# A change to a kernel

A Trainium2 kernel in raw Bass. Each change is traced through the code before it is run; then its result is given, and at the end why.

## The inputs

From the reference program:

~~~python
D_MODEL = 2048
BATCH = 1
SEQ = 256
DEPTH = 1
CHUNK = 64
N_MIXERS = 2
N_RWKV = (DEPTH + N_MIXERS - 1) // N_MIXERS
N_MAMBA = DEPTH // N_MIXERS
RWKV_HEAD = 64
RWKV_HEADS = D_MODEL // RWKV_HEAD
LORA_DECAY = 96
LORA_ICLR = 96
LORA_VALUE = 64
LORA_GATE = 256
GN_EPS = 64e-5
SSM_INNER = 2 * D_MODEL
SSM_HEAD = 64
SSM_HEADS = SSM_INNER // SSM_HEAD
SSM_GROUPS = 8
SSM_HPG = SSM_HEADS // SSM_GROUPS
SSM_STATE = 128
SSM_CONV = 4
SSM_BC = SSM_GROUPS * SSM_STATE
SSM_CONV_DIM = SSM_INNER + 2 * SSM_BC
SSM_PROJ = SSM_INNER + SSM_CONV_DIM + SSM_HEADS
FFN_HIDDEN = 5504
FFN_CONV = 3
RMS_EPS = 1e-6
N_MOD = 6
PLE_DIM = 256
ATTN_WIDTH = D_MODEL // 2
CONV_WIDTH = D_MODEL - ATTN_WIDTH
HEAD_DIM = 64
N_Q_HEADS = ATTN_WIDTH // HEAD_DIM
N_KV_HEADS = 4
GQA_GROUP = N_Q_HEADS // N_KV_HEADS
KV_WIDTH = N_KV_HEADS * HEAD_DIM
WINDOW = 128
BLOCK = 128
ROT_DIM = HEAD_DIM // 4
ROPE_THETA = 500000.0
CONV_K = 3
CONV_GROUPS = 16
EPS = 1e-6
NEG_INF = -1e30
def setup_inputs(seed=0):
    out = dict(first_inputs(seed))
    for name, value in second_inputs(seed + 1).items():
        if name != "x":
            out[name + "_2"] = value
    return out
def setup_inputs(seed=0):
    import zlib
    import numpy as np
    out = dict(_drawn_inputs(seed))
    spreads = {}
    factors = {'rwkv_w1': 4.282,
     'rwkv_w2': 4.278,
     'rwkv_a0': 3.441,
     'rwkv_ln_b': 8.0,
     'ffn_conv_b': 8.0,
     'norm_gain_2': 4.23,
     'q_norm_gain_2': 200.0,
     'k_norm_gain_2': 200.0,
     'attn_sinks_2': 64.0,
     'ple_gate_norm_gain_2': 198.5,
     'b_ple_gate_2': 200.0,
     'ple_norm_gain_2': 200.0,
     'w_ple_gate_2': 2.954}
    for name, (base, spread) in spreads.items():
        noise = np.random.default_rng([zlib.crc32(name.encode()), seed]).standard_normal(out[name].shape)
        drawn = base * np.exp(spread * noise) if base else spread * noise
        out[name] = jnp.asarray(drawn.astype(out[name].dtype))
    for name, factor in factors.items():
        out[name] = (out[name] * factor).astype(out[name].dtype)
    return out
~~~

## The kernel

This version passes the check below. Parts that the changes do not touch are left out, as marked.

~~~python
from contextlib import ExitStack
import numpy as np
import concourse.bass as bass
from concourse import mybir
F32 = mybir.dt.float32
F32R = mybir.dt.float32r
ACT = mybir.ActivationFunctionType
ALU = mybir.AluOpType
AX_X = mybir.AxisListType.X
D = 2048
S = 256
P = 128
NT = D // P
TT = S // P
CH = 64
NCH = S // CH
HD = 64
NH = D // HD
LORA = 96
FF = 5504
FT = FF // P
RING = 4
BANKS = 4
E05 = float(np.exp(-0.5))
RMS_EPS, GN_EPS, NEG = 1e-6, 64e-5, -1e30
ROT, THETA, WINDOW = 16, 500000.0, 128
QH, KVH = 16, 4
PHASES = [("w1", 1, 1, 1, 0), ("w2", 1, NT, NT, 0), ("a1", 1, 1, 1, 0), ("a2", 1, NT, NT, 0), ("g1", 2, 2, 2, 0),
# ... lines 29 to 32 left out
UNIT, TILE, STEP, HALF = {}, {}, {}, {}
HALF_STEPS = []
# ... lines 35 to 39 left out
WB = 4
PARAM_COLS = [("ada_b", 96), ("ada_t", 96), ("n_mix_pre", NT), ("n_mix_post", NT), ("n_ffn_pre", NT),
# ... lines 42 to 45 left out
CONST_COLS = [("ident", P), ("gmask", P), ("smask", S), ("blk2", 2), ("cen", P), ("ones", 1),
              ("eps", 2), ("cos", S), ("sin", S), ("perm", P), ("amask", 3 * P)]
def columns(cols):
    at, n = {}, 0
    for name, w in cols:
        at[name] = (n, n + w)
        n += w
    return at, n
PCOL, NPARAM = columns(PARAM_COLS)
CCOL, NCONST = columns(CONST_COLS)
def constants():
    c = np.zeros((P, NCONST), np.float32)
    put = lambda name, a: c.__setitem__((slice(0, a.shape[0]), slice(*CCOL[name])), a)
    i, j = np.arange(P)[:, None], np.arange(P)[None, :]
    put("ident", (i == j).astype(np.float32))
    s, t = i % CH, j % CH
    put("gmask", np.where(j < CH, s < t, s <= t).astype(np.float32))
    put("smask", np.broadcast_to((np.arange(S) % CH != 0).astype(np.float32), (P, S)))
    put("blk2", (i // HD == np.arange(2)[None, :]).astype(np.float32))
    put("cen", (i == j) - (i // HD == j // HD).astype(np.float32) / np.float32(HD))
    put("ones", np.ones((P, 1), np.float32))
    put("eps", np.broadcast_to(np.array([RMS_EPS, GN_EPS], np.float32), (P, 2)))
    half = ROT // 2
    inv = np.power(np.float32(THETA), -np.arange(half, dtype=np.float32) * np.float32(2.0) / np.float32(ROT))
    ang = np.arange(S, dtype=np.float32)[None, :] * inv.astype(np.float32)[:, None]
    cos, sin, perm = np.ones((HD, S), np.float32), np.zeros((HD, S), np.float32), np.zeros((P, P), np.float32)
    cos[:half] = cos[half:ROT] = np.cos(ang)
    sin[:half] = sin[half:ROT] = np.sin(ang)
    for b in (0, HD):
        for d in range(half):
            perm[b + half + d, b + d] = -1.0
            perm[b + d, b + half + d] = 1.0
    put("cos", np.concatenate([cos, cos]))
    put("sin", np.concatenate([sin, sin]))
    put("perm", perm)
    diag, prev = np.where(i >= j, 0.0, NEG), np.where(i + P - j < WINDOW, 0.0, NEG)
    put("amask", np.concatenate([diag, prev, diag], axis=1).astype(np.float32))
    return c
class Chain:
    def __init__(self, eng, sem):
        self.eng, self.sem, self.n, self.it, self.per = eng, sem, 0, None, 0
    def add(self, ins):
        self.n += 1
        ins.then_inc(self.sem, 1)
    def __call__(self, ins):
        self.add(ins)
        self.sync()
    def sync(self):
        self.eng.wait_ge(self.sem, self.n if self.it is None else self.it * self.per + self.n)
    def loop(self, n, per):
        with self.eng.Fori(0, n) as it:
            self.it, self.per, start = it, per, self.n
            yield it
            assert self.n - start == per, (self.n - start, per)
        self.it, self.n = None, start + n * per
def build(nc, t, out, stage=99, dbg=None):
    with ExitStack() as ctx:
        def sb(name, shape):
            return ctx.enter_context(nc.sbuf_tensor(name, shape, F32))
        def sem(name):
            return ctx.enter_context(nc.semaphore(name))
        def param(name, i=None, n=1):
            a, b = PCOL[name]
            return prm[:, a:b] if i is None else prm[:, a + i:a + i + n]
        def param_at(name, off, i):
            return prm[:, bass.ds(PCOL[name][0] + off + i, 1)]
        def const(name):
            return cst[:, slice(*CCOL[name])]
        ring = sb("ring", [P, RING, 2048])
        prm = sb("prm", [P, NPARAM])
        cst = sb("cst", [P, NCONST])
        mod = sb("mod", [P, 96])
        omu = sb("omu", [P, 6 * NT])
        sc1 = sb("sc1", [P, NT])
        sums = sb("sums", [P, 4])
        oka = sb("oka", [P, NT])
        nmax = sb("nmax", [P, 2 * QH])
        den = sb("den", [P, 2 * QH])
        esink = sb("esink", [P, 2 * QH])
        rt = sb("rt", [P, 64])
        rs = sb("rs", [P, 64])
        bon = sb("bon", [P, 64])
        uw = sb("uw", [P, S])
        sg = sb("sg", [P, 2, S])
        px = sb("px", [P, 4 * NCH, CH + 1])
        pend = sb("pend", [P, NT, NCH])
        tmp = sb("tmp", [P, 1024])
        base = nc.sbuf_base
        def place(name, kib, shape, dt=F32):
            return nc.alloc_sbuf_tensor_at(name, shape, dt, offset=base + int(kib * 1024))
        mixb = place("mixb", 0, [P, NT, S])
        cum = place("cum", 16, [P, NT, S])
        bk_t = place("bk", 32, [P, 8192])
        ar_t = place("ar", 64, [P, 8192])
        zb = place("zb", 96, [P, 4096])
        cb = place("cb", 112, [P, D])
        h = place("h", 120, [P, NT, S])
        mixa = place("mixa", 136, [P, NT, S])
        xlo = place("xlo", 0, [P, NT, S], F32R)
        xhi = place("xhi", 16, [P, NT, S], F32R)
        whi = place("whi", 32, [P, WB, 1024], F32R)
        wlo = place("wlo", 48, [P, WB, 1024], F32R)
        yhi = place("yhi", 64, [P, NT, S], F32R)
        ylo = place("ylo", 80, [P, NT, S], F32R)
        hidhi = place("hidhi", 64, [P, FT, S], F32R)
        hidlo = place("hidlo", 64 + FT, [P, FT, S], F32R)
        prob = place("prob", 64, [P, QH, 3 * P])
        qk = place("qk", 88, [P, 10, S])
        qsq = place("qsq", 98, [P, 10, S])
        cvhi = place("cvhi", 88, [P, 8, S], F32R)
        cvlo = place("cvlo", 96, [P, 8, S], F32R)
        avhi = place("avhi", 104, [P, 8, S], F32R)
        avlo = place("avlo", 112, [P, 8, S], F32R)
        sga = place("sga", 120, [P, 8, S])
        vtok = place("vtok", 128, [P, 2, S])
        ptr = place("ptr", 130, [P, 2, 3 * P])
        ee = place("ee", 64, [P, NT, S])
        esq = place("esq", 80, [P, NT, S])
        ps = ctx.enter_context(nc.psum_tensor("ps", [P, 8, 512], F32))
        ld_c = sem("ld_c")
        ld_par = sem("ld_par")
        ld_x = sem("ld_x")
        ld_p = sem("ld_p")
        e_rdy = sem("e_rdy")
        e_fin = sem("e_fin")
        sprd = sem("sprd")
        gate_e = sem("gate_e")
        ld_ada = [[sem(f"ld_ada{q}_{j}") for j in range(4)] for q in range(3)]
        landed = [sem(f"landed{j}") for j in range(RING)]
        pe_step = sem("pe_step")
        tile_free = sem("tile_free")
        ada_used = sem("ada_used")
        mod_rdy = sem("mod_rdy")
        silu_c = sem("silu_c")
        dve_own = sem("dve_own")
        mix_a = sem("mix_a")
        mix_b = sem("mix_b")
        h_rdy = sem("h_rdy")
        xn_rdy = sem("xn_rdy")
        rms_sq = [sem(f"rms_sq{k}") for k in range(7)]
        rms_sum = sem("rms_sum")
        rms_root = sem("rms_root")
        rms_rec = sem("rms_rec")
        rms_bc = sem("rms_bc")
        lora_act = sem("lora_act")
        cum_rdy = sem("cum_rdy")
        hs_sum = sem("hs_sum")
        hs_max = sem("hs_max")
        hs_root = sem("hs_root")
        hs_rec = sem("hs_rec")
        hs_bc = sem("hs_bc")
        hs_used = sem("hs_used")
        pw_rdy = sem("pw_rdy")
        kf_rdy = sem("kf_rdy")
        bk_rdy = sem("bk_rdy")
        gab_mm = sem("gab_mm")
        gab_rdy = sem("gab_rdy")
        gab_tr = sem("gab_tr")
        pair_rdy = sem("pair_rdy")
        inv_rdy = sem("inv_rdy")
        rexp = sem("rexp")
        ar_rdy = sem("ar_rdy")
        c_g, e_g = sem("c_g"), sem("e_g")
        c_v, e_v = sem("c_v"), sem("e_v")
        c_bk, e_bk = sem("c_bk"), sem("e_bk")
        c_tt, e_tt = sem("c_tt"), sem("e_tt")
        c_r, e_r = sem("c_r"), sem("e_r")
        c_u, e_u = sem("c_u"), sem("e_u")
        c_y, e_y = sem("c_y"), sem("e_y")
        c_s, e_s = sem("c_s"), sem("e_s")
        bonp = sem("bonp")
        bon_sum = sem("bon_sum")
        bon_cp = sem("bon_cp")
        cen_mm = sem("cen_mm")
        cen_ev = sem("cen_ev")
        gn_bc = sem("gn_bc")
        gn_m1 = sem("gn_m1")
        gn_ln = sem("gn_ln")
        x_done = sem("x_done")
        cv_act = sem("cv_act")
        cv_silu = sem("cv_silu")
        hid_rdy = sem("hid_rdy")
        st_out = sem("st_out")
        w_hi = sem("w_hi")
        w_lo = sem("w_lo")
        y_hi = sem("y_hi")
        y_lo = sem("y_lo")
        x_hi = sem("x_hi")
        x_lo = sem("x_lo")
        x_spill = sem("x_spill")
        x_back = sem("x_back")
        cv_hi = sem("cv_hi")
        cz = sem("cz")
        at = {n: sem("at_" + n) for n in ("sum", "root", "rec", "bc", "nrm", "cp", "rot", "qk", "sc", "sce",
                                          "max", "exp", "es", "pr", "tr", "tre", "pv", "gs", "cc")}
        block = ctx.enter_context(nc.Block())
        bk_f, ar_f = bk_t[:], ar_t[:]
        bk = bk_f.rearrange("p (i c a t) -> p i c a t", i=NT, c=NCH, a=2)
        ar = ar_f.rearrange("p (i c a t) -> p i c a t", i=NT, c=NCH, a=2)
        bkv = bk_f.rearrange("p (n a t) -> p n a t", a=2, t=CH)
        arv = ar_f.rearrange("p (n a t) -> p n a t", a=2, t=CH)
        yc = h
        xr = mixa
        ada4 = bk_f.rearrange("p (s n) -> p s n", s=4)
        ada2 = zb[:].rearrange("p (s n) -> p s n", s=2)
        pt = sg
        gs = mixb[:].rearrange("p i s -> p (i s)").rearrange("p (n t) -> p n t", t=P)
        flat_h = h[:].rearrange("p i s -> p (i s)")
        bkt = flat_h[:, 0:2048].rearrange("p (i m) -> p i m", m=P)
        tt_ = flat_h[0:CH, 2048:4096].rearrange("p (n t) -> p n t", t=CH)
        flat_c = cum[:].rearrange("p i s -> p (i s)")
        rr = flat_c[0:CH, 0:2048]
        uv = flat_c[:, 2048:4096]
        pair = zb[:].rearrange("p (t s) -> p t s", s=CH)
        st = tmp[:].rearrange("p (i v) -> p i v", v=HD)
        gab = mixb[0:CH].rearrange("p i s -> p (i s)").rearrange("p (n t) -> p n t", t=CH // 2)
        gab4 = gab.rearrange("p (c i e) t -> p c i e t", c=NCH, e=2)
        gs4 = gs.rearrange("p (i e) t -> p i e t", e=2)
        def split64(a):
            return a.rearrange("p (c t) -> p c t", t=CH)
        def bk_tile(i, a):
            return bkv[:, bass.ds(i * NCH, NCH), a, :]
        def ar_tile(i, a):
            return arv[:, bass.ds(i * NCH, NCH), a, :]
        MIX = {"r": 0, "k": 1, "v": 2, "w": 3, "a": 4, "g": 5}
        MIX_BUF = {"w": mixa, "a": mixb, "g": mixa, "k": mixb, "r": mixa, "v": mixb}
        ADA_PARTS = [(0, 32, 4), (32, 64, 2), (64, 96, 2)]
        def ada_slot(part, j):
            return (ada4 if part == 0 else ada2)[:, j, :]
        @block.sync
        def _(sp):
            sp.dma_start(cb[:], t["c"]).then_inc(ld_c, 16)
            sp.dma_start(cst[:], t["const"]).then_inc(ld_par, 16)
            sp.dma_start(prm[:], t["param"]).then_inc(ld_par, 16)
            sp.dma_start(mixa[:].rearrange("p i s -> p (i s)"), t["x"]).then_inc(ld_x, 16)
            def load(u, src, width, it=None, parts=P):
                sp.dma_start(ring[0:parts, u % RING, 0:width], src).then_inc(landed[u % RING], 16)
            released = {}
            for name, nu, _, ns, split in PHASES:
                for k in range(nu):
                    released[UNIT[name] + k] = (w_lo, HALF[name] + 2 * k + 2) if split else \
                        (pe_step, STEP[name] + (k + 1) * ns // nu)
            def stream(name, src, n, split=True):
                b = UNIT[name]
                rounds = n // RING
                for k in range(RING):
                    sp.wait_ge(*released[b + k - RING])
                    load(b + k, src[k], 2048)
                if rounds > 1:
                    with sp.Fori(1, rounds) as it:
                        for k in range(RING):
                            if split:
                                sp.wait_ge(w_lo, it * (2 * RING) + (HALF[name] + 2 * (k - RING) + 2))
                            else:
                                sp.wait_ge(pe_step, it * RING + (STEP[name] + k + 1 - RING))
                            load(b + k, src[bass.ds(it * RING + k, 1)].rearrange("o p n -> (o p) n"), 2048)
                for k in range(rounds * RING, n):
                    sp.wait_ge(*released[b + k - RING])
                    load(b + k, src[k], 2048)
            def few(name, srcs, parts=P):
                b = UNIT[name]
                for k, src in enumerate(srcs):
                    if b + k >= RING:
                        sp.wait_ge(*released[b + k - RING])
                    load(b + k, src, src.shape[1], parts=parts)
            few("w1", [t["w1"]])
            few("w2", [t["w2"]], LORA)
            few("a1", [t["a1"]])
            few("a2", [t["a2"]], LORA)
            few("g1", [t["g1"][k] for k in range(2)])
            stream("k", t["wk"], NT, False)
            stream("r", t["wr"], NT, False)
            stream("v", t["wv"], NT, False)
            few("g2", [t["g2"][k] for k in range(2)])
            stream("wo", t["wo"], NT)
            stream("fi", t["fi"], 2 * FT)
            b = UNIT["fo"]
            for r in range(2):
                def body(it):
                    for k in range(12):
                        if r == 0:
                            sp.wait_ge(*released[b + k - RING])
                        else:
                            sp.wait_ge(w_lo, it * 24 + (HALF["fo"] + 2 * (k - RING) + 2))
                        lo = 2048 * (k % 3)
                        w = min(2048, FT * P - lo)
                        src = t["fo"][k // 3] if r == 0 else \
                            t["fo"][bass.ds(it * 4 + k // 3, 1)].rearrange("o p n -> (o p) n")
                        load(b + k, src[:, lo:lo + w], w)
                if r == 0:
                    body(0)
                else:
                    with sp.Fori(1, NT // 4) as it:
                        body(it)
            sp.wait_ge(pe_step, STEP["wo"])
# ... lines 341 to 353 left out
        def _(pool):
            def ada(part):
                lo, hi, n = ADA_PARTS[part]
                def load(j, it):
                    src = t["ada"][lo + j] if it is None else \
                        t["ada"][bass.ds(it * n + (lo + j), 1)].rearrange("o p n -> (o p) n")
                    pool.dma_start(ada_slot(part, j), src).then_inc(ld_ada[part][j], 16)
                for j in range(n):
                    load(j, None)
                with pool.Fori(1, (hi - lo) // n) as it:
                    for j in range(n):
                        pool.wait_ge(ada_used, it * n + (lo + j + 1 - n))
                        load(j, it)
            ada(0)
# ... lines 368 to 376 left out
        def _(pe):
            mm = nc.tensor.matmul
            ident = const("ident")
            def rms(k, sq, phase=None):
# ... lines 381 to 390 left out
                for tt in range(TT):
                    m = mm(ps[:, 7, S + tt * P:S + tt * P + P], rs[:, tt:tt + 1].to_broadcast([P, P]), ident,
                           start=True, stop=True)
                m.then_inc(rms_bc, 1)
            def unit_in(u, it=None, rounds=1):
                v = 16 * (u // RING + 1)
                pe.wait_ge(landed[u % RING], v if it is None else it * (16 * rounds) + v)
            def bank_free(tile, it=None, per=BANKS):
                if tile >= BANKS:
                    pe.wait_ge(tile_free, tile + 1 - BANKS if it is None else it * per + (tile + 1 - BANKS))
            def k_tiles(w, act, bank, n=NT, m=P):
                for k in range(n):
                    last = mm(ps[0:m, bank, 0:S], w[:, k * m:(k + 1) * m], act[:, k, :],
                              start=k == 0, stop=k == n - 1)
                return last
            def project(name, act, n, first=0):
                u0, t0 = UNIT[name], TILE[name]
                def one(k, it):
                    unit_in(u0 + k, it)
                    bank_free(t0 + k, it)
                    k_tiles(ring[:, (u0 + k) % RING], act, (t0 + k) % BANKS).then_inc(pe_step, 1)
                for k in range(first, -(-first // 4) * 4):
                    one(k, None)
                with pe.Fori(-(-first // 4), n // 4) as it:
                    for k in range(4):
                        one(k, it)
            def half_in(name, j, it=None, rounds=1):
                v = HALF[name] + j + 1
                pe.wait_ge(w_lo, v if it is None else it * (8 * rounds) + v)
                return (HALF[name] + j) % WB
            def split_tiles(slot, n, xh, xl, k0, bank, first, last):
                for k in range(n):
                    w_h, w_l = whi[:, slot, k * P:(k + 1) * P], wlo[:, slot, k * P:(k + 1) * P]
                    mm(ps[:, bank, 0:S], w_h, xh(k0 + k), start=first and k == 0, stop=False)
                    mm(ps[:, bank, 0:S], w_h, xl(k0 + k), start=False, stop=False)
                    m = mm(ps[:, bank, 0:S], w_l, xh(k0 + k), start=False, stop=last and k == n - 1)
                return m
            def tiles_of(a, b=None):
                return lambda k: a[:, k, :] if b is None or k < 8 else b[:, k - 8, :]
            def project_split(name, xh, xl, n):
                def one(k, it):
                    bank_free(TILE[name] + k, it)
                    for x in range(2):
                        slot = half_in(name, 2 * k + x, it)
                        split_tiles(slot, 8, xh, xl, 8 * x, (TILE[name] + k) % BANKS, x == 0, x == 1).then_inc(pe_step, 1)
                if n >= 8:
                    with pe.Fori(0, n // 4) as it:
                        for k in range(4):
                            one(k, it)
                for k in range(n // 4 * 4 if n >= 8 else 0, n):
                    one(k, None)
            def lora_out(name, width, kt, act, per_unit):
                for k in range(NT):
                    u = UNIT[name] + k // per_unit
                    if k % per_unit == 0:
                        unit_in(u)
                    bank_free(TILE[name] + k)
                    w = ring[0:width, u % RING].rearrange("p (q m) -> p q m", q=kt)
                    o = (k % per_unit) * P
                    for q in range(kt):
                        m = mm(ps[:, (TILE[name] + k) % BANKS, 0:S], w[:, q, o:o + P], act[q],
                               start=q == 0, stop=q == kt - 1)
                    m.then_inc(pe_step, 1)
            def head_sums(src, bank):
                for i in range(NT):
                    for tt in range(TT):
                        m = mm(ps[:, bank, tt * NH + 2 * i:tt * NH + 2 * i + 2], src(i, tt), const("blk2"),
                               start=True, stop=True)
                return m
            def head_spread(val, i, bank, col):
                for tt in range(TT):
                    m = spread_pair(val, tt * NH + 2 * i, bank, col + tt * P)
                return m
            def spread_pair(val, at_col, bank, col):
                for e in range(2):
                    m = mm(ps[e * HD:(e + 1) * HD, bank, col:col + P],
                           val[:, at_col + e:at_col + e + 1].to_broadcast([P, HD]), ident, start=True, stop=True)
                return m
            pe.wait_ge(ld_par, 32)
# ... lines 470 to 506 left out
            HC = CH // 2
            pe.wait_ge(bk_rdy, 4)
            pe.wait_ge(hs_used, 8)
            for half in range(2):
                for g in range(8):
# ... lines 512 to 516 left out
                    for n in range(16):
                        c, i, b = g // 2, n, HD * (g % 2)
                        m = mm(ps[0:CH, 4 + g % 4, n * HC:(n + 1) * HC], bk[b:b + HD, i, c, 0, :],
                               ar[b:b + HD, i, c, 0, half * HC:(half + 1) * HC], start=True, stop=True)
                    m.then_inc(gab_mm, 1)
                pe.wait_ge(gab_rdy, 8 * half + 8)
# ... lines 523 to 533 left out
            for c in range(NCH):
# ... lines 535 to 560 left out
                for k in range(CH):
                    m = nc.tensor.transpose(ps[0:CH, k // 16, (k % 16) * NH:(k % 16 + 1) * NH],
                                            pair[ro:ro + NH, k, :], ident[ro:ro + NH, ro:ro + NH])
                m.then_inc(c_tt, 1)
                pe.wait_ge(e_bk, c + 1)
                def r_at(hh):
                    n = hh % 2 * NT + hh // 2
                    return ps[0:CH, 4 + n // 8, (n % 8) * HD:(n % 8 + 1) * HD]
# ... lines 569 to 642 left out
            with pe.Fori(0, NT // 4) as it:
                for k in range(4):
                    bank_free(TILE["fo"] + k, it)
                    for x in range(6):
                        slot = half_in("fo", 6 * k + x, it, 3)
                        split_tiles(slot, min(8, FT - 8 * x), tiles_of(hidhi), tiles_of(hidlo), 8 * x,
                                    (TILE["fo"] + k) % BANKS, x == 0, x == 5).then_inc(pe_step, 1)
            rms(3, mixb, "fo")
# ... lines 651 to 699 left out
            def pv(n):
                i, b = n // 2, HD * (n % 2)
                kv = (2 * (i // 4) + n % 2) * HD
                pe.wait_ge(at["tre"], n + 1)
                if n % 2 == 0 and i >= 2:
                    pe.wait_ge(at["gs"], i - 1)
                o = ps[b:b + HD, 6 + i % 2]
                p = ptr[:, n % 2]
                mm(o[:, 0:P], vtok[:, 0, kv:kv + HD], p[:, 0:P], start=True, stop=True)
                mm(o[:, P:S], vtok[:, 0, kv:kv + HD], p[:, P:2 * P], start=True, stop=False)
                mm(o[:, P:S], vtok[:, 1, kv:kv + HD], p[:, 2 * P:3 * P], start=False, stop=True).then_inc(at["pv"], 1)
# ... lines 711 to 731 left out
        def _(act):
            A = nc.scalar.activation
            def at_tile(buf, i):
                return buf[:, bass.ds(i, 1), :].rearrange("p o s -> p (o s)")
            def bank(t):
                return ps[:, t % BANKS, 0:S]
            def squares(k, src, waits=None, base=0):
                for q in range(4):
                    if waits is not None:
                        act.wait_ge(waits, base + 4 * (q + 1))
                    A(mixb[:, 4 * q:4 * q + 4, :], src[:, 4 * q:4 * q + 4, :], ACT.Square).then_inc(rms_sq[k], 1)
            def root(k):
                act.wait_ge(rms_sum, k + 1)
                A(rt[:, 0:TT], ps[:, 7, 0:TT], ACT.Sqrt, scale=1.0 / D, bias=const("eps")[:, 0:1]).then_inc(rms_root, 1)
            def modulate(dst, r, piece, scale, bias):
                with act.Fori(0, 4) as it:
                    act.wait_ge(xn_rdy, it + (4 * piece + 1))
                    for k in range(4):
                        i = it * 4 + k
                        src = mixa if r == 0 else dst
                        b = bias(i) if bias else 0.0
                        A(at_tile(dst, i), at_tile(src, i), ACT.Identity, scale=scale(i), bias=b).then_inc(h_rdy, 1)
                act.wait_ge(h_rdy, NT * (r + 1))
            def mix(name):
                m = MIX[name]
                with act.Fori(0, NT) as it:
                    A(at_tile(MIX_BUF[name], it), at_tile(h, it), ACT.Identity,
                      scale=omu[:, bass.ds(it + m * NT, 1)]).then_inc(mix_a, 1)
            phase = {p[0]: p for p in PHASES}
            def hi_part(name, j, it=None, rounds=1):
                u = UNIT[name] + j
                v = 16 * (u // RING + 1)
                act.wait_ge(landed[u % RING], v if it is None else it * (16 * rounds) + v)
                n = 2048 if name != "fo" or j % 3 < 2 else (FT - 32) * P
                for x in range(2):
                    hf = HALF[name] + 2 * j + x
                    if hf >= WB:
                        v = STEP[name] + 2 * j + x - WB + 1
                        act.wait_ge(pe_step, HALF_STEPS[hf - WB] if it is None else it * (8 * rounds) + v)
                    m = min(1024, n - 1024 * x)
                    A(whi[:, hf % WB, 0:m], ring[:, u % RING, 1024 * x:1024 * x + m], ACT.Copy).then_inc(w_hi, 1)
            def evac(name, n, ops, after=None):
                _, nu, nt, ns, split = phase[name]
                s0, t0, q, per = STEP[name], TILE[name], ns // nt, nu // nt
                def one(k, it, last=False):
                    if split:
                        for j in range(per * k + 1, per * (k + 1) + 1):
                            if not (last and j == per * (k + 1)):
                                hi_part(name, j, it, per)
                            elif after:
                                hi_part(after, 0)
                    act.wait_ge(pe_step, s0 + q * (k + 1) if it is None else it * (4 * q) + (s0 + q * (k + 1)))
                    ops(k if it is None else it * 4 + k, bank(t0 + k)).then_inc(tile_free, 1)
# ... lines 785 to 793 left out
            def split_x(k, src, wait, base):
                for q in range(4):
                    act.wait_ge(wait, base + 4 * (q + 1))
                    A(xhi[:, 4 * q:4 * q + 4, :], src[:, 4 * q:4 * q + 4, :], ACT.Copy).then_inc(x_hi, 1)
# ... lines 798 to 823 left out
            def key_ops(i, b):
                A(bk_tile(i, 1), split64(b), ACT.Copy)
                A(ar_tile(i, 0), split64(b), ACT.Identity, scale=param_at("k_k", 0, i))
                return A(ar_tile(i, 1), split64(b), ACT.Square, scale=param_at("k_k", 0, i))
# ... lines 828 to 832 left out
            def r_tile(k, it=None):
                act.wait_ge(pe_step, STEP["r"] + k + 1 if it is None else it * 4 + (STEP["r"] + k + 1))
                i = k if it is None else it * 4 + k
                A(ar_tile(i, 1), split64(bank(TILE["r"] + k)), ACT.Copy).then_inc(tile_free, 1)
# ... lines 837 to 850 left out
            for half in range(2):
                for g in range(4):
                    act.wait_ge(gab_tr, 4 * half + g + 1)
                    A(pair[:, 32 * half + 8 * g:32 * half + 8 * g + 8, :].rearrange("p t s -> p (t s)"),
                      ps[:, 4 + g, :], ACT.Copy).then_inc(pair_rdy, 1)
            mix("v")
# ... lines 857 to 881 left out
            for q in range(8):
                act.wait_ge(gn_m1, 2 * q + 2)
                for e in range(2):
                    i = 2 * q + e
                    A(yc[:, i, :], yc[:, i, :], ACT.Identity, scale=param("ln_w", i), bias=param("ln_b", i)).then_inc(gn_ln, 1)
            def raw_and_square(dst, sq=mixb):
                def ops(i, b):
                    A(at_tile(dst, i), b, ACT.Copy)
                    return A(at_tile(sq, i), b, ACT.Square)
                return ops
# ... lines 892 to 935 left out
            def k_ops(i, b):
                A(qk[:, i, :], b, ACT.Identity, scale=param("kg"))
                return A(qsq[:, i, :], b, ACT.Square)
# ... lines 939 to 945 left out
            def q_ops(i, b):
                A(at_tile(qk, i + 2), b, ACT.Identity, scale=param("qg"))
                return A(at_tile(qsq, i + 2), b, ACT.Square)
# ... lines 949 to 963 left out
                def reach(sem, per, v):
                    act.wait_ge(sem, i * per + v)
                def split(k):
                    if k < 4 or it is not None:
                        hi_part("zc", k if it is not None else 4 * i + k, it)
                    else:
                        hi_part("zo", 0)
# ... lines 971 to 1010 left out
            def gate_tile(k, it, last=False):
                if not last:
                    hi_part("pg", k + 1, it)
                act.wait_ge(pe_step, s0 + 2 * k + 2 if it is None else it * 8 + (s0 + 2 * k + 2))
                v = 2 * NT + k - 3
                act.wait_ge(x_done, v if it is None else it * 4 + v)
                A(tmp[:, (k % 4) * S:(k % 4 + 1) * S], bank(t0 + k), ACT.Sigmoid,
                  bias=param_at("b_gate", 0, k if it is None else it * 4 + k)).then_inc(tile_free, 1)
# ... lines 1019 to 1024 left out
        def _(dve):
            V = nc.vector
            own = Chain(dve, dve_own)
            def at_tile(buf, i):
                return buf[:, bass.ds(i, 1), :].rearrange("p o s -> p (o s)")
            def ada(part):
                lo, hi, n = ADA_PARTS[part]
                for it in own.loop((hi - lo) // n, 1):
                    for j in range(n):
                        dve.wait_ge(ld_ada[part][j], it * 16 + 16)
                        w = ada_slot(part, j)
                        V.tensor_tensor_reduce(out=w, in0=w, in1=cb[:], scale=1.0, scalar=0.0, op0=ALU.mult,
                                               op1=ALU.add, accum_out=sums[:, j:j + 1]).then_inc(ada_used, 1)
                    dve.wait_ge(ada_used, it * n + (lo + n))
                    own(V.tensor_copy(mod[:, bass.ds(it * n + lo, n)], sums[:, 0:n]))
                own(V.tensor_tensor(mod[:, lo:hi], mod[:, lo:hi], prm[:, lo:hi], ALU.add))
            def mix(name, n):
                m, buf = MIX[name], MIX_BUF[name]
                with dve.Fori(0, NT) as it:
                    dve.wait_ge(mix_a, it + (n * NT + 1))
                    d = at_tile(buf, it)[:, 1:S]
                    V.scalar_tensor_tensor(d, at_tile(h, it)[:, 0:S - 1], param_at("mu", m * NT, it), d,
                                           ALU.mult, ALU.add).then_inc(mix_b, 1)
            def lo_part(name, j, it=None, rounds=1):
                u = UNIT[name] + j
                n = 2048 if name != "fo" or j % 3 < 2 else (FT - 32) * P
                for x in range(2):
                    hf = HALF[name] + 2 * j + x
                    dve.wait_ge(w_hi, hf + 1 if it is None else it * (8 * rounds) + (hf + 1))
                    m = min(1024, n - 1024 * x)
                    V.tensor_tensor(wlo[:, hf % WB, 0:m], ring[:, u % RING, 1024 * x:1024 * x + m],
                                    whi[:, hf % WB, 0:m].bitcast(F32), ALU.subtract).then_inc(w_lo, 1)
            def lo_parts(name, n, after, per=1):
                rounds = n // (4 * per) - 1
                if rounds > 0:
                    with dve.Fori(0, rounds) as it:
                        for j in range(1, 4 * per + 1):
                            lo_part(name, j, it, per)
                for j in range(max(rounds, 0) * 4 * per + 1, n):
                    lo_part(name, j)
                lo_part(after, 0)
            def lo_x(k, src, sem_hi, hi, lo, sem_lo):
                for q in range(4):
                    dve.wait_ge(sem_hi, 4 * k + q + 1)
                    V.tensor_tensor(lo[:, 4 * q:4 * q + 4, :], src[:, 4 * q:4 * q + 4, :],
                                    hi[:, 4 * q:4 * q + 4, :].bitcast(F32), ALU.subtract).then_inc(sem_lo, 1)
            def rec(k):
                dve.wait_ge(rms_root, k + 1)
                V.reciprocal(rs[:, 0:TT], rt[:, 0:TT]).then_inc(rms_rec, 1)
            def spread(k, dst, src, sem, base=0):
                dve.wait_ge(rms_bc, k + 1)
                for q in range(4):
                    V.tensor_tensor(dst[:, 4 * q:4 * q + 4, :], src[:, 4 * q:4 * q + 4, :],
                                    ps[:, 7, S:2 * S].unsqueeze(1).to_broadcast([P, 4, S]), ALU.mult).then_inc(sem, 1)
            def residual(k, gate, gain):
                own(V.tensor_tensor(sc1[:], gate, gain, ALU.mult))
                rec(k)
                spread(k, cum, cum, sprd)
                dve.wait_ge(sprd, 4 * (1 if k == 1 else 2))
                with dve.Fori(0, NT) as it:
                    V.scalar_tensor_tensor(at_tile(xr, it), at_tile(cum, it), sc1[:, bass.ds(it, 1)], at_tile(xr, it),
                                           ALU.mult, ALU.add).then_inc(x_done, 1)
                dve.wait_ge(x_done, NT * (1 if k == 1 else 2))
            dve.wait_ge(ld_par, 32)
            own.add(V.tensor_scalar(omu[:], param("mu"), -1.0, 1.0, ALU.mult, ALU.add))
            own.add(V.tensor_scalar(oka[:], param("k_a"), -1.0, 1.0, ALU.mult, ALU.add))
            own.add(V.memset(px[:, :, 0:1], 1.0))
            own(V.tensor_tensor(prm[:, 0:96], param("ada_b"), param("ada_t"), ALU.add))
            rec(0)
            dve.wait_ge(ld_x, 16)
            dve.wait_ge(silu_c, 1)
            ada(0)
            V.scalar_tensor_tensor(sc1[:], mod[:, NT:2 * NT], 1.0, param("n_mix_pre"), ALU.add, ALU.mult).then_inc(mod_rdy, 1)
            spread(0, mixa, mixa, xn_rdy)
            mix("w", 0)
            mix("a", 1)
            with dve.Fori(0, NT) as it:
                dve.wait_ge(tile_free, it + (TILE["w2"] + 1))
                V.tensor_tensor_scan(at_tile(cum, it), const("smask"), at_tile(cum, it), 0.0, ALU.mult, ALU.add).then_inc(cum_rdy, 1)
            mix("g", 2)
            mix("k", 3)
            mix("r", 4)
            ada(1)
            dve.wait_ge(hs_sum, 1)
            V.tensor_scalar(rt[:], ps[:, 4, 0:64], 1e-24, None, ALU.max).then_inc(hs_max, 1)
            dve.wait_ge(hs_root, 1)
            V.reciprocal(rs[:], rt[:]).then_inc(hs_rec, 1)
            for b in range(8):
                dve.wait_ge(hs_bc, b + 1)
                d = arv[:, 8 * b:8 * b + 8, 0, :]
                V.tensor_tensor(d, d, split64(ps[:, 4 + b % 4, :]), ALU.mult).then_inc(hs_used, 1)
            dve.wait_ge(hs_used, 8)
            for q in range(4):
                n = slice(16 * q, 16 * q + 16)
                dve.wait_ge(kf_rdy, q + 1)
                kf = split64(mixb[:, 4 * q:4 * q + 4, :].rearrange("p i s -> p (i s)"))
                own.add(V.tensor_tensor(bkv[:, n, 1, :], bkv[:, n, 1, :], kf, ALU.mult))
                own(V.tensor_tensor(bkv[:, n, 0, :], bkv[:, n, 0, :], arv[:, n, 0, :], ALU.mult))
                own.add(V.scalar_tensor_tensor(arv[:, n, 0, :], arv[:, n, 0, :], -1.0, px[:, :, 0:CH], ALU.mult, ALU.mult))
                own.add(V.tensor_tensor(bkv[:, n, 1, :], bkv[:, n, 1, :], split64(tmp[:]), ALU.mult))
                V.tensor_tensor(bkv[:, n, 0, :], bkv[:, n, 0, :], split64(tmp[:]), ALU.mult).then_inc(bk_rdy, 1)
            HC = CH // 2
            for half in range(2):
                mask = const("gmask")[0:CH, half * HC:(half + 1) * HC].unsqueeze(1).to_broadcast([CH, 16, HC])
                if half:
                    dve.wait_ge(gab_tr, 4)
                for g in range(8):
                    dve.wait_ge(gab_mm, 8 * half + g + 1)
                    V.tensor_tensor(gab4[:, g // 2, :, g % 2, :], ps[0:CH, 4 + g % 4, :].rearrange("p (n t) -> p n t", t=HC),
                                    mask, ALU.mult).then_inc(gab_rdy, 1)
            mix("v", 5)
            dve.wait_ge(pair_rdy, 8)
            own(V.memset(zb[:, 0:4096:CH + 1], 1.0))
            wide = ps[:, 4:8, :].rearrange("p b n -> p (b n)")
            for r in range(1, CH):
                cuts = [(0, r, wide)] if r < 16 else [(0, r // 2, wide), (r // 2, r, tmp[:])]
                for lo, hi, room in cuts:
                    o = room[:, 0:(hi - lo) * (r - lo)].rearrange("p (j s) -> p j s", s=r - lo)
                    own.add(V.tensor_tensor(o, pair[:, lo:r, lo:hi].rearrange("p s j -> p j s"),
                                            pair[:, r, lo:r].unsqueeze(1).to_broadcast([P, hi - lo, r - lo]), ALU.mult))
                own.sync()
                for lo, hi, room in cuts:
                    o = room[:, 0:(hi - lo) * (r - lo)].rearrange("p (j s) -> p j s", s=r - lo)
                    own.add(V.tensor_reduce(pair[:, r, lo:hi], o, AX_X, ALU.add))
                own.sync()
            dve.sem_inc(inv_rdy, 1)
            for c in range(NCH):
                for g in range(8):
                    dve.wait_ge(c_g, 8 * c + g + 1)
                    V.tensor_tensor(gs4[:, g // 2 * 4:g // 2 * 4 + 4, g % 2, :], ps[:, g, :].rearrange("p (n t) -> p n t", t=P),
                                    const("gmask").unsqueeze(1).to_broadcast([P, 4, P]), ALU.mult).then_inc(e_g, 1)
                dve.wait_ge(c_tt, c + 1)
                V.tensor_copy(tt_.rearrange("p n t -> p t n"),
                              ps[0:CH, 0:4, :].rearrange("p b n -> p (b n)").rearrange("p (t n) -> p t n", n=NH)).then_inc(e_tt, 1)
                dve.wait_ge(c_u, c + 1)
                V.tensor_copy(uv[0:CH, :], ps[0:CH, 0:4, :].rearrange("p b n -> p (b n)")).then_inc(e_u, 1)
                dve.wait_ge(c_s, c + 1)
                s_new = ps[:, 6:8, :].rearrange("p b n -> p (b n)").rearrange("p (i v) -> p i v", v=HD)
                if c:
                    own(V.tensor_tensor(st, s_new, st, ALU.add))
                    s_new = st
                V.tensor_tensor(st, s_new, pend[:, :, c:c + 1].to_broadcast([P, NT, HD]), ALU.mult).then_inc(e_s, 1)
                dve.wait_ge(e_s, c + 1)
            for it in own.loop(NT, 1):
                own.add(V.scalar_tensor_tensor(split64(at_tile(h, it)), bk_tile(it, 1), param_at("r_k", 0, it),
                                               ar_tile(it, 1), ALU.mult, ALU.mult))
            own.sync()
            dve.sem_inc(bonp, 1)
            dve.wait_ge(bon_sum, 1)
            V.tensor_copy(bon[:], ps[:, 4, 0:64]).then_inc(bon_cp, 1)
            dve.wait_ge(hs_root, 2)
            V.reciprocal(rs[:], rt[:]).then_inc(hs_rec, 1)
            def y_end(q):
                dve.wait_ge(gn_ln, 2 * q + 2)
                yq = yc[:, 2 * q:2 * q + 2, :]
                own(V.tensor_tensor(yq, yq, mixa[:, 2 * q:2 * q + 2, :], ALU.add))
                for e in range(2):
                    i = 2 * q + e
                    dve.wait_ge(pe_step, STEP["g2"] + i + 1)
                    V.tensor_tensor(yc[:, i, :], yc[:, i, :], ps[:, (TILE["g2"] + i) % BANKS, 0:S], ALU.mult).then_inc(tile_free, 1)
            for q in range(8):
                dve.wait_ge(gn_bc, q + 1)
                yq, vq = yc[:, 2 * q:2 * q + 2, :], mixa[:, 2 * q:2 * q + 2, :]
                V.tensor_tensor(yq, yq, ps[:, 4 + q % 2, :].rearrange("p (i s) -> p i s", s=S), ALU.mult).then_inc(gn_m1, 1)
                V.tensor_tensor(vq, vq, ps[:, 6 + q % 2, :].rearrange("p (i s) -> p i s", s=S), ALU.mult).then_inc(gn_m1, 1)
                if q:
                    y_end(q - 1)
            y_end(7)
            lo_x(0, yc, y_hi, yhi, ylo, y_lo)
            lo_part("wo", 0)
            lo2, hi2, _ = ADA_PARTS[2]
            def ada_pair(k, it):
                for j in range(2):
                    v = 16 * (k + 1)
                    dve.wait_ge(ld_ada[2][j], v if it is None else it * 64 + v)
                    w = ada_slot(2, j)
                    V.tensor_tensor_reduce(out=w, in0=w, in1=cb[:], scale=1.0, scalar=0.0, op0=ALU.mult,
                                           op1=ALU.add, accum_out=sums[:, j:j + 1]).then_inc(ada_used, 1)
                n = lo2 + 2 * (k + 1)
                dve.wait_ge(ada_used, n if it is None else it * 8 + n)
                m = lo2 + 2 * k
                own(V.tensor_copy(mod[:, m:m + 2] if it is None else mod[:, bass.ds(it * 8 + m, 2)], sums[:, 0:2]))
            for it in own.loop(NT // 4 - 1, 4):
                for k in range(4):
                    lo_part("wo", k + 1, it)
                    ada_pair(k, it)
            for k in range(NT - 4, NT):
                lo_part("wo", k + 1) if k < NT - 1 else lo_part("fi", 0)
                ada_pair(k, None)
            own(V.tensor_tensor(mod[:, lo2:hi2], mod[:, lo2:hi2], prm[:, lo2:hi2], ALU.add))
            dve.wait_ge(ld_x, 32)
            residual(1, mod[:, 2 * NT:3 * NT], param("n_mix_post"))
            V.scalar_tensor_tensor(sc1[:], mod[:, 4 * NT:5 * NT], 1.0, param("n_ffn_pre"), ALU.add, ALU.mult).then_inc(mod_rdy, 1)
            rec(2)
            spread(2, h, xr, xn_rdy)
            lo_x(0, h, x_hi, xhi, xlo, x_lo)
            s0, t0 = STEP["fi"], TILE["fi"]
            def conv_pair(j, it, k0):
                for e in range(2):
                    k = k0 + e
                    kk = 2 * j + e
                    if k + 1 < 2 * FT:
                        lo_part("fi", k + 1, it)
                    else:
                        lo_part("fo", 0)
                    dve.wait_ge(cv_act, k + 1 if it is None else it * 4 + (k + 1))
# ... lines 1231 to 1238 left out
                own(V.tensor_tensor(g, g, v, ALU.mult))
                hi = at_tile(hidhi, j)
                own(V.tensor_copy(hi, g))
                V.tensor_tensor(at_tile(hidlo, j), g, hi.bitcast(F32), ALU.subtract).then_inc(hid_rdy, 1)
            dve.wait_ge(pe_step, STEP["fi"])
            dve.wait_ge(x_spill, 16)
# ... lines 1245 to 1276 left out
            dve.wait_ge(at["sce"], QH)
            own.add(V.tensor_reduce(nmax[:, 0:QH], prob[:, :, 0:P], AX_X, ALU.max))
            own(V.tensor_reduce(nmax[:, QH:2 * QH], prob[:, :, P:3 * P], AX_X, ALU.max))
            sink2 = param("sink").unsqueeze(1).to_broadcast([P, 2, QH])
            two = lambda a: a.rearrange("p (a n) -> p a n", a=2)
            own(V.tensor_tensor(two(nmax[:]), two(nmax[:]), sink2, ALU.max))
# ... lines 1283 to 1287 left out
            own(V.reciprocal(den[:], den[:]))
            V.tensor_tensor(prob[:, :, 0:P], prob[:, :, 0:P], den[:, 0:QH].unsqueeze(2).to_broadcast([P, QH, P]), ALU.mult)
            V.tensor_tensor(prob[:, :, P:3 * P], prob[:, :, P:3 * P],
                            den[:, QH:2 * QH].unsqueeze(2).to_broadcast([P, QH, 2 * P]), ALU.mult).then_inc(at["pr"], 1)
            s0, t0 = STEP["zc"], TILE["zc"]
            dve.sem_inc(at["cc"], 1)
            def conv_tile(i, it):
                def reach(sem, per, v):
                    dve.wait_ge(sem, i * per + v)
                def split(k):
                    if k < 4 or it is not None:
                        lo_part("zc", k if it is not None else 4 * i + k, it)
                    else:
                        lo_part("zo", 0)
# ... lines 1302 to 1363 left out
_LAID = ["c", "const", "param", "x", "ada", "w1", "w2", "a1", "a2", "g1", "wk", "wr", "wv", "g2", "wo", "fi", "fo",
         "zin", "wp", "p", "zo", "pg"]
def lay_out(a):
    f = {k: np.asarray(v) for k, v in a.items()}
    def units(w):
        k, m = w.shape
        return np.ascontiguousarray(w.reshape(k // P, P, m // P, P).transpose(2, 1, 0, 3)).reshape(m // P, P, -1)
    def rows(w):
        k, m = w.shape
        return np.ascontiguousarray(w.reshape(k // P, P, m).transpose(1, 0, 2)).reshape(P, -1)
    def halves(w):
        return np.ascontiguousarray(w.reshape(2, P, 2, D // 2).transpose(2, 1, 0, 3)).reshape(2, P, -1)
    def vec(v):
        return np.asarray(v).reshape(-1, P).T
    out = {"c": np.tile(f["c"].reshape(1, D), (P, 1)), "const": constants()}
    heads = [8 * (i // 4) + i % 4 + 4 * b for i in range(8) for b in range(2)]
    cols = np.concatenate([np.arange(n * HD, (n + 1) * HD) for n in heads])
    aw, kw, cw = QH * HD, KVH * HD, D - QH * HD
    seg = np.cumsum([0, aw, kw, kw, aw, cw, cw, cw, cw])
    fc = lambda w: w.reshape(-1, 2, FT, P).transpose(0, 2, 1, 3).reshape(-1, 2 * FT * P)
    par = {
# ... lines 1385 to 1390 left out
        "n2": vec(f["norm_gain_2"][0]), "qg": np.tile(f["q_norm_gain_2"][0], 2)[:, None],
        "kg": np.tile(f["k_norm_gain_2"][0], 2)[:, None],
        "sink": np.tile(f["attn_sinks_2"][0][heads][None, :], (P, 1)), "cw": vec(f["conv_w_2"][0].reshape(-1)),
# ... lines 1394 to 1396 left out
    out["param"] = np.ascontiguousarray(np.concatenate([par[n] for n, _ in PARAM_COLS], axis=1))
    out["x"] = rows(f["x"][0].T)
    out["p"] = rows(f["p_2"][0, 0].T)
    out["ada"] = np.ascontiguousarray(f["ada_w"].T).reshape(96, P, D)
    out["w1"], out["a1"] = rows(f["rwkv_w1"][0]), rows(f["rwkv_a1"][0])
    out["w2"], out["a2"] = f["rwkv_w2"][0], f["rwkv_a2"][0]
    out["g1"], out["g2"] = units(f["rwkv_g1"][0]), halves(f["rwkv_g2"][0])
# ... lines 1404 to 1409 left out
    conv = np.stack([x.reshape(D, cw // P, P) for x in (c_c, c_h, c_b, gc)], axis=2).reshape(D, -1)
    out["zin"] = units(np.concatenate([k, v, q[:, cols], ga[:, cols], conv], axis=1))
    out["wp"] = halves(f["w_ple_proj_2"][0])
    out["zo"] = units(np.concatenate([f["w_out_2"][0][:aw][cols], f["w_out_2"][0][aw:]], axis=0))
    out["pg"] = units(f["w_ple_gate_2"][0])
    return out
def kernel(**inputs):
    import concourse.bacc as _bacc
    from concourse.bass_utils import run_bass_kernel_spmd as _run
    laid = lay_out(inputs)
    nc = _bacc.Bacc("TRN2", target_bir_lowering=False, num_devices=1)
    t = {n: nc.dram_tensor(f"in_{n}", laid[n].shape, F32, kind="ExternalInput").ap() for n in _LAID}
    out = nc.dram_tensor("out_0", (P, NT * S), F32, kind="ExternalOutput").ap()
    t["spill"] = nc.dram_tensor("spill", (P, NT * S), F32, kind="Internal").ap()
    build(nc, t, out)
    r = _run(nc, [{f"in_{n}": laid[n] for n in _LAID}], core_ids=[0])
    got = r.results[0]["out_0"]
    return got.reshape(P, NT, S).transpose(2, 1, 0).reshape(1, S, D)
~~~

## The check

Each version is built for the chip and then run in the instruction-level simulator with its race detector on. The run must end, and the outputs must be finite and agree with the reference within bounds. A version can fail by a data race, a semaphore race, a deadlock, NaN or inf, wrong values, a read of memory that it has not written, or a refusal by the build. The simulator fills memory that was never written with NaN and refuses most reads of bytes that still belong to an earlier tile. The race detector takes semaphore waits and drains, with what follows from them, as order. Queue order serves between TensorE's matmuls and transposes, except in the row-tile case below; on another engine it does not order a compute instruction's write after an earlier compute instruction's read, whatever the distance. It also counts as data races, when nothing orders them, two engines on one PSUM bank and 32-partition quadrant, reads included; two matmuls from different row tiles of one tiling mode into one bank and quadrant; and two Pool instructions in which different Q7 cores both read or both write the same 16 partitions, the cores being counted from each operand's start partition. A wait on an engine's compute instruction covers its earlier compute instructions. Most reads of SBUF or PSUM bytes last written under another tensor's name are refused, padding included.

## Change 1, to the kernel above

~~~diff
--- before.py
+++ after.py
@@ -137,7 +137,7 @@
         cum = place("cum", 16, [P, NT, S])
         bk_t = place("bk", 32, [P, 8192])
         ar_t = place("ar", 64, [P, 8192])
-        zb = place("zb", 96, [P, 4096])
+        zb = place("zb", 96, [P, (CH + 1) * CH])
         cb = place("cb", 112, [P, D])
         h = place("h", 120, [P, NT, S])
         mixa = place("mixa", 136, [P, NT, S])
@@ -247,7 +247,7 @@
         yc = h
         xr = mixa
         ada4 = bk_f.rearrange("p (s n) -> p s n", s=4)
-        ada2 = zb[:].rearrange("p (s n) -> p s n", s=2)
+        ada2 = zb[:, 0:4096].rearrange("p (s n) -> p s n", s=2)
         pt = sg
         gs = mixb[:].rearrange("p i s -> p (i s)").rearrange("p (n t) -> p n t", t=P)
         flat_h = h[:].rearrange("p i s -> p (i s)")
@@ -256,7 +256,8 @@
         flat_c = cum[:].rearrange("p i s -> p (i s)")
         rr = flat_c[0:CH, 0:2048]
         uv = flat_c[:, 2048:4096]
-        pair = zb[:].rearrange("p (t s) -> p t s", s=CH)
+        pair = zb[:, 0:4096].rearrange("p (t s) -> p t s", s=CH)
+        pair_2 = zb[:].rearrange("p (b m) -> p b m", b=2)
         st = tmp[:].rearrange("p (i v) -> p i v", v=HD)
         gab = mixb[0:CH].rearrange("p i s -> p (i s)").rearrange("p (n t) -> p n t", t=CH // 2)
         gab4 = gab.rearrange("p (c i e) t -> p c i e t", c=NCH, e=2)
@@ -1136,17 +1137,37 @@
             dve.wait_ge(pair_rdy, 8)
             own(V.memset(zb[:, 0:4096:CH + 1], 1.0))
             wide = ps[:, 4:8, :].rearrange("p b n -> p (b n)")
-            for r in range(1, CH):
+            ta = pair_2[:, :, 0:HC * CH].rearrange("p b (t s) -> p b t s", s=CH)
+            for r in range(1, HC):
                 cuts = [(0, r, wide)] if r < 16 else [(0, r // 2, wide), (r // 2, r, tmp[:])]
-                for lo, hi, room in cuts:
-                    o = room[:, 0:(hi - lo) * (r - lo)].rearrange("p (j s) -> p j s", s=r - lo)
-                    own.add(V.tensor_tensor(o, pair[:, lo:r, lo:hi].rearrange("p s j -> p j s"),
-                                            pair[:, r, lo:r].unsqueeze(1).to_broadcast([P, hi - lo, r - lo]), ALU.mult))
+                rooms = [room[:, 0:2 * (hi - lo) * (r - lo)].rearrange("p (b j s) -> p b j s", b=2, s=r - lo)
+                         for lo, hi, room in cuts]
+                for (lo, hi, _), o in zip(cuts, rooms):
+                    own.add(V.tensor_tensor(o, ta[:, :, lo:r, lo:hi].rearrange("p b s j -> p b j s"),
+                                            ta[:, :, r, lo:r].unsqueeze(2).to_broadcast([P, 2, hi - lo, r - lo]),
+                                            ALU.mult))
                 own.sync()
-                for lo, hi, room in cuts:
-                    o = room[:, 0:(hi - lo) * (r - lo)].rearrange("p (j s) -> p j s", s=r - lo)
-                    own.add(V.tensor_reduce(pair[:, r, lo:hi], o, AX_X, ALU.add))
+                for (lo, hi, _), o in zip(cuts, rooms):
+                    own.add(V.tensor_reduce(ta[:, :, r, lo:hi], o, AX_X, ALU.add))
                 own.sync()
+            def product(dst, left, right, rows, cols, ks):
+                n, m, k = rows[1] - rows[0], cols[1] - cols[0], ks[1] - ks[0]
+                o = wide[:, 0:n * m * k].rearrange("p (t s k) -> p t s k", t=n, k=k)
+                own(V.tensor_tensor(o, left[:, slice(*rows), slice(*ks)].unsqueeze(2).to_broadcast([P, n, m, k]),
+                                    right[:, slice(*ks), slice(*cols)].rearrange("p k s -> p s k").unsqueeze(1)
+                                    .to_broadcast([P, n, m, k]), ALU.mult))
+                own(V.tensor_reduce(dst[:, slice(*rows), slice(*cols)], o, AX_X, ALU.add))
+            t1, z = pair[:, 0:HC, 0:HC], pair[:, 0:HC, HC:CH]
+            a21, t2 = pair[:, HC:CH, 0:HC], pair[:, HC:CH, HC:CH]
+            for g in range(0, HC, 8):
+                step = min(HC, 2048 // (8 * (HC - g)) // 8 * 8)
+                for a in range(0, HC, step):
+                    product(z, a21, t1, (a, a + step), (g, g + 8), (g, HC))
+            for g in range(8, HC + 8, 8):
+                step = min(HC, 2048 // (8 * g) // 8 * 8)
+                for a in range(0, HC, step):
+                    product(a21, t2, z, (g - 8, g), (a, a + step), (0, g))
+            own(V.memset(z, 0.0))
             dve.sem_inc(inv_rdy, 1)
             for c in range(NCH):
                 for g in range(8):
~~~

### Trace

1. Hunks in order.
 - `zb` grows from 4096 to `(CH + 1) * CH` = 4160 columns at offset 96 KiB.
 - `ada2` and `pair` take `zb[:, 0:4096]`. New `pair_2` views all of `zb` as `[P, 2, 2080]`.
 - In the Vector block, the 63-row substitution becomes a 31-row one on two diagonal blocks through `ta`, using `wide` (PSUM banks 4 to 7) and `tmp`. Then come two block products through `product`, then `V.memset(z, 0.0)`. `dve_own` counts change. `inv_rdy` keeps its one increment.

2. Does the larger `zb` reach `cb`? `zb` spans 96 KiB plus 16640 bytes, so its last 256 bytes lie on the first 256 bytes of `cb` (112 KiB), which `ada_pair` still reads later. The question is which accesses touch columns 4096 to 4159. `memset(zb[:, 0:4096:CH + 1])` names 0, 65, ..., 4095, which is 64 elements. `ada2` and `pair` stop at 4095. `ta` slices `pair_2[:, :, 0:2048]`; for b=1 element (t, s) is 2080 + 64t + s. The view could reach 4127, but every use takes s below 32: t=31, s=31 gives 2080 + 1984 + 31 = 4095. No access enters the shared bytes, so `cb` keeps its own writer.

3. Does b=1 name the right block? 2080 + 64t + s = 64(32+t) + (32+s), row 32+t and column 32+s of `pair`. Block b=0 is rows and columns 0 to 31. The two lie apart, and the 2080 offset is exactly the diagonal step.

4. Row loop, shapes. At r=1 the cut is (0, 1, wide): output `[P, 2, 1, 1]`, the first input `ta[:, :, 0:1, 0:1]` rearranged, the second `ta[:, :, 1, 0:1].unsqueeze(2)`. At r=15, 2\*15\*15 = 450 columns. At r=16 the cuts are (0, 8) with 2\*8\*16 = 256 in `wide` and (8, 16) with 2\*8\*8 = 128 in `tmp`. At r=31 they are (0, 15): 2\*15\*31 = 930 of 2048, and (15, 31): 2\*16\*16 = 512 of 1024. All fit their rooms.

5. Row loop, values. The old line computed T[r, j] as the sum over s of A[r, s] T[s, j], with ones on the diagonal. The new one does the same in each block, since block b=1 uses only A22. The upper entries inside a block are read when s<j; the `gmask` product made those zero before the transposes, and no reduce writes above the diagonal (`hi` is at most r). The second cut may start its sum at lo because T[s, j] is zero for s<lo<=j.

6. Row loop, order. Both products are added, then `own.sync()` waits for all of them; both reduces follow, then another sync. A reduce overwrites row r only after the products that read row r are complete. The next row's product overwrites `wide` only after the reduce that read it. The two reduces write disjoint columns 0:lo' and lo':r. The generator `rooms` is a list over `cuts`, and `zip` unpacks three-element cuts correctly.

7. Operand legality. Each tensor operand has the partition in dim 0 plus three free dims. The Trainium skill's page "DVE: scalar operands, raw-bit mode, write accounting and state across instructions" names the layout as three 3-D patterns, and the SBUF page says the partition count is carried separately, so three free dims fit. All later steps (64, 2080, 1, 0) stay within a partition row. The products have two SBUF inputs starting at partition 0 and fp32 output in PSUM; the reduces have one PSUM input. Neither breaks the one-PSUM-input rule. A broadcast is only on inputs.

8. First product loop: `product(z, a21, t1, (a, a+step), (g, g+8), (g, HC))`. For g=0, 2048//256 = 8, step 8, four trips, 8\*8\*32 = 2048 columns. For g=8, 2048//192 = 10, rounded to 8, 8\*8\*24 = 1536. For g=16, step 16, 16\*8\*16 = 2048. For g=24, step 32, 32\*8\*8 = 2048. Every step divides 32, so `z` is completely filled. T1[k, s] is zero for k<g<=s, so starting k at g drops nothing. `z` = A21 T1.
 `z` shares no elements with `a21` or `t1`.

9. Second loop: g=8: step 32, 8\*32\*8 = 2048. g=16: step 16, 2048. g=24: step 8, 8\*8\*24 = 1536. g=32: step 8, 2048. Rows g-8 to g-1 of `a21` get T2[t, 0:g] times z[0:g, s]; T2 is zero for k>t, so stopping at g is exact. The result overwrites `a21`, but this loop reads only `t2` and `z`. Is the order right? For T = (I - A)^-1 the lower block is T2 A21 T1, and that is what the two loops form. Each block also carries its unit diagonal from the memset.

10. Broadcast shapes: left `[P, n, k]` unsqueezed at 2 and spread to `[P, n, m, k]`; right `[P, k, m]` rearranged to `[P, m, k]`, unsqueezed at 1. The reduce over X gives `[P, n, m]`, matching `dst`. `HC` is set above in the same function.

11. Scratch hazards in `product`: both calls go through `own(...)`, which waits at once, so write, read and rewrite of `wide` are each ordered. The last `memset(z)` comes after the last product reading `z` has been waited for. It restores the zeros that the PE transposes `pair[ro:ro+NH, k, :]` read for rows 0 to 31, columns 32 to 63. `own` syncs it before `dve.sem_inc(inv_rdy, 1)`.

12. Bank sharing with other engines: the old r=63 used 31\*63 = 1953 columns, already all four banks 4 to 7, up to `inv_rdy`. The new maximum of 2048 touches the same banks and quadrants in the same window, after `pair_rdy` reached 8, which follows ACT's reads of banks 4 to 7. The PE's waits before the c loop are left out; the window's end marker is unchanged. `tmp` stays in the same interval.

13. Semaphore counts: old row additions were 15\*2 + 48\*4 = 222; new are 30 + 16\*4 = 94, plus 22 products at two each, plus one. `Chain` derives each wait from its own `n`, and later `own.loop` calls take the new start. Printed waits of other engines never name `dve_own`.

14. Could an unseen use of whole `zb[:]` exist? The DMA loads go through `ada_slot`, which uses the trimmed `ada2`; printed uses are all bounded. Rounding differs, in fp32.

15. Forecast: the riskiest new access is `ta` with b=1 beside `cb`, closed by the column bound of 32, whose last element is 4095. The sizing of `wide` peaks at exactly 2048, the algebra holds, and every dependent pair has a wait. No fault was found, so a pass is expected, with small residue for left-out lines.

Verdict before the run: it passes the check (chance of passing: 90 in 100).

### Result

The version passed the check.

## Why change 1 passed

A near version read memory that it had not written, or went out of bounds:

~~~text
RuntimeError: Attempt to read data for sbuf tensor zb_2_54 (id: 30) accessed memory that's potentially conflicting with
  - zb_53 (line 135, 
~~~

From that version to this one:

~~~diff
--- before.py
+++ after.py
@@ -138,6 +138,5 @@
         bk_t = place("bk", 32, [P, 8192])
         ar_t = place("ar", 64, [P, 8192])
-        zb = place("zb", 96, [P, 4096])
-        zb_2 = place("zb_2", 96, [P, (CH + 1) * CH])
+        zb = place("zb", 96, [P, (CH + 1) * CH])
         cb = place("cb", 112, [P, D])
         h = place("h", 120, [P, NT, S])
@@ -249,5 +248,5 @@
         xr = mixa
         ada4 = bk_f.rearrange("p (s n) -> p s n", s=4)
-        ada2 = zb[:].rearrange("p (s n) -> p s n", s=2)
+        ada2 = zb[:, 0:4096].rearrange("p (s n) -> p s n", s=2)
         pt = sg
         gs = mixb[:].rearrange("p i s -> p (i s)").rearrange("p (n t) -> p n t", t=P)
@@ -258,6 +257,6 @@
         rr = flat_c[0:CH, 0:2048]
         uv = flat_c[:, 2048:4096]
-        pair = zb[:].rearrange("p (t s) -> p t s", s=CH)
-        pair_2 = zb_2[:].rearrange("p (b m) -> p b m", b=2)
+        pair = zb[:, 0:4096].rearrange("p (t s) -> p t s", s=CH)
+        pair_2 = zb[:].rearrange("p (b m) -> p b m", b=2)
         st = tmp[:].rearrange("p (i v) -> p i v", v=HD)
         gab = mixb[0:CH].rearrange("p i s -> p (i s)").rearrange("p (n t) -> p n t", t=CH // 2)
~~~

The easiest place to break is the second view of the A/inverse buffer. `pair_2` needs a 2080-column step to reach the lower diagonal block, so it needs 4160 columns. It must still read bytes that ACT wrote through `pair`.

The line that keeps this right is `zb = place("zb", 96, [P, (CH + 1) * CH])`, with both `pair` and `pair_2` taken from `zb`. The near version placed a separate `zb_2` at the same offset. Its first product read `ta` under that name, over bytes written as `zb`. The message names exactly that pair, `zb_2_54` against `zb_53`. The rule comes from the check's text and the message: most reads of bytes last written under another tensor's name are refused.

The wider tensor also lies on the first 256 bytes of `cb`, but no access goes there. The b=1 block ends at 2080 + 64·31 + 31 = 4095, and `ada2` and `pair` stop at `0:4096`.

The arithmetic also holds. `product(z, a21, t1, ...)` gives A21·T1, `product(a21, t2, z, ...)` gives T2·A21·T1, and each call fills at most 2048 columns of `wide`. `own(...)` waits after every product and reduce, and `own(V.memset(z, 0.0))` restores the zero block before `inv_rdy`.

On a chip. No chip run of this version is shown, and a pass in the simulator leaves that open.

The trace in hindsight. The forecast was right. Steps 2 and 3 decided the layout: the last element is 4095 and the 2080 offset lands on the lower diagonal block. Steps 8 to 11 decided the values and the order. Neither step 2 nor step 3 states the tensor-name rule for `pair_2`, which the near version broke; step 1 only notes that the view is of `zb`.

Step 7 is false in "fp32 output in PSUM; the reduces have one PSUM input": for r from 16 to 31 the second cut uses `tmp[:]`, which is SBUF. Its "Each tensor operand has the partition in dim 0 plus three free dims" is also false: the reduce outputs, such as `ta[:, :, r, lo:hi]`, have two. The operands stay legal.

The counts 94, 22 products and 2048 columns recount correctly. Step 12 rested partly on left-out PE waits and step 14 on unseen uses of `zb`; the pass settles both for the simulator.

To carry over. When a new strided view needs a larger buffer over existing data, check that it is a view of the tensor under whose name the data was written, and that the elements actually accessed stop short of the neighbour its padding overlaps.
